# A change to a kernel

A Trainium2 kernel in Tile. Each change is traced through the code before it is run; then its result is given, and at the end why.

## The inputs

From the reference program:

~~~python
D_MODEL = 1024
BATCH = 1
SEQ = 2048
DEPTH = 1
DEC_BATCH = 8
DEC_SEQ = 8
PAST_LEN = 1024
PAGE_SIZE = 128
MIX_WIDTH = D_MODEL
SB_HEADS = 8
SB_HEAD_DIM = (MIX_WIDTH // 2) // SB_HEADS
SB_WIDTH = SB_HEADS * SB_HEAD_DIM
SB_BLOCK = 128
SB_BIAS_HI = -5.0
SB_BIAS_LO = -9.0
DN_HEADS = 4
DN_HEAD_DIM = (MIX_WIDTH - SB_WIDTH) // DN_HEADS
DN_WIDTH = DN_HEADS * DN_HEAD_DIM
DN_CONV = 4
DN_CHUNK = 64
D_FF = 256 * ((8 * D_MODEL // 3 + 255) // 256)
FFN_CONV = 3
NORM_EPS = 1e-6
N_MOD = 6
IN_COLS = 3 * SB_WIDTH + 3 * DN_WIDTH + 2 * DN_HEADS + DN_WIDTH
kernel_name = 'hybrid_stickbreak_gdn_convffn_adaln_step'
~~~

The reference program's inputs, by name, type and shape:

~~~text
x_prompt: float32 [1, 2048, 1024]
x_sample: float32 [8, 8, 1024]
c_prompt: float32 [1, 1024]
c_sample: float32 [8, 1024]
cache_k: float32 [1, 80, 128, 8, 64]
cache_v: float32 [1, 80, 128, 8, 64]
page_table: int32 [8, 8]
state_delta: float32 [1, 8, 4, 128, 128]
state_dn_conv: float32 [1, 8, 3, 1536]
state_ffn_conv: float32 [1, 8, 2, 5632]
w_ada: float32 [1, 1024, 6144]
b_ada: float32 [1, 6144]
g_attn_norm: float32 [1, 1024]
w_in: float32 [1, 1024, 3592]
g_q: float32 [1, 64]
g_k: float32 [1, 64]
sb_bias: float32 [1, 8]
g_sb_out: float32 [1, 64]
w_dn_conv: float32 [1, 4, 1536]
a_log: float32 [1, 4]
dt_bias: float32 [1, 4]
g_dn_out: float32 [1, 128]
w_out: float32 [1, 1024, 1024]
g_ffn_norm: float32 [1, 1024]
w_up: float32 [1, 1024, 5632]
w_ffn_conv: float32 [1, 3, 5632]
w_down: float32 [1, 2816, 1024]
~~~

## The kernel

This version passes the check below. Parts that the changes do not touch are left out, as marked.

~~~python
from contextlib import ExitStack
import concourse.bass as bass
import concourse.tile as tile
from concourse import mybir
from concourse._compat import with_exitstack
from concourse.masks import make_identity
F32 = mybir.dt.float32
F32R = mybir.dt.float32r
I32 = mybir.dt.int32
AF = mybir.ActivationFunctionType
ALU = mybir.AluOpType
AX = mybir.AxisListType
PSUM = bass.MemoryType.PSUM
DRAM = bass.MemoryType.DRAM
D = 1024
KD = D // 128
NP = 2048
NB, NS = 8, 8
T = NP + NB * NS
NT = T // 128 + 1
H, HD = 8, 64
DH, DD = 4, 128
# ... lines 23 to 29 left out
def rows(t):
    return min(128, T - 128 * t)
def bc(ap, shape, dim):
    return ap.unsqueeze(dim).to_broadcast(shape)
# ... lines 34 to 42 left out
):
    nc = tc.nc
    dve, act, pool, pe, sp = nc.vector, nc.scalar, nc.gpsimd, nc.tensor, nc.sync
    xs = [x_prompt[0][128 * t:128 * t + 128, :] for t in range(16)]
# ... lines 47 to 70 left out
    ident = ctile([128, 128], "ident")
# ... lines 72 to 74 left out
    def select(out, in_, pattern, op, fill, base, cm):
        pool.affine_select(out=out, in_=in_, pattern=pattern, compare_op=op,
                           fill=fill, base=base, channel_multiplier=cm)
    def tri(name, n=128, blk=None, cond=None, on=1.0, off=0.0, pl=const):
        m = pl.tile([n, n], F32, name=name)
# ... lines 80 to 85 left out
            select(v, v, [[blk, n // blk], [0, blk]], ALU.is_ge, off, blk - 1, -1)
        return m
    GE, GT = ALU.is_ge, ALU.is_gt
    P_GT_F = (1, -1, 0, GT)
    F_GE_P = (-1, 1, 0, GE)
# ... lines 91 to 114 stand in the diff
    B1 = ctile([128, KD, 9], "B1")
    A2 = ctile([128, KD, 9], "A2")
    B2 = ctile([128, KD, 9], "B2")
    cT = ctile([128, KD, 32], "cT")
    mod12 = ctile([128, 2, 512], "mod12")
    ba = ctile([128, NT, 8], "ba")
    dve.memset(ba, 0.0)
    beta, Gc, eg, neg, es, egl, cc, sk, ssq_q = (
        ctile([128, NT, DH], n) for n in ("beta", "Gc", "eg", "neg", "es", "egl", "cc", "sk", "ssq_q"))
    mhalf = ctile([128, 4], "mhalf")
    pool.memset(mhalf, -0.5)
    egs = ctile([128, NB, DH], "egs")
# ... lines 127 to 132 left out
    def rsqrt(pl, x, n, scale, name):
        k = x.shape[1]
        s = pl.tile([128, 16], F32, name=name + "_s", tag="rsq_s", bufs=4)
        act.activation(s[:n, :k], x, AF.Sqrt, bias=epst[:n], scale=scale)
        r = pl.tile([128, 16], F32, name=name + "_r", tag="rsq_r", bufs=4)
        dve.reciprocal(r[:n, :k], s[:n, :k])
        return r
    def rsqrt_pow(pl, x, n, k, scale, name):
        m = pl.tile([128, 4], F32, name=name + "_m", tag="rsl_m", bufs=3)
        dve.tensor_scalar(out=m[:n, :k], in0=x, scalar1=scale, scalar2=EPS, op0=ALU.mult, op1=ALU.add)
        r = pl.tile([128, 4], F32, name=name + "_r", tag="rsl_r", bufs=3)
# ... lines 144 to 161 stand in the diff
        dve.tensor_tensor(out=md, in0=mp, in1=bada, op=ALU.add)
# ... lines 163 to 169 stand in the diff
                src = tp[:, 32 * c:32 * c + 9]
                if dst is B1 or dst is B2:
                    dve.tensor_copy(dst[:, k, :], src)
                else:
# ... lines 174 to 227 stand in the diff
            for a, b in ((lh, rh), (lh, rl), (ll, rh)):
                pe.matmul(out, lhsT=a(k), rhs=b(k), start=(i == 0), stop=(i == 3 * nk - 1))
                i += 1
    def split_rows(pl, src, nk, n, tag, bufs, rb):
        out = []
        for k in range(nk):
            raw = pl.tile([128, n], F32, name=tag + "r", tag=tag + "r", bufs=rb)
            sp.dma_start(out=raw, in_=src[128 * k:128 * k + 128, :])
            w = pl.tile([128, 2, n], F32R, name=tag, tag=tag, bufs=bufs)
            act.copy(w[:, 0, :], raw)
            dve.tensor_tensor(out=w[:, 1, :], in0=raw, in1=w[:, 0, :], op=ALU.subtract)
            out.append(w)
# ... lines 240 to 275 stand in the diff
            sp.dma_start(out=cdr[0:4, :], in_=w_dn_conv[0][:, cs_])
            sp.dma_start(out=cdr[4:28, :], in_=state_dn_conv[0].rearrange("b i c -> (b i) c")[:, cs_])
            tp = ps1.tile([128, 512], F32, name="tpd", tag="tp", bufs=1)
            for c in range(4):
                pe.transpose(tp[:, 28 * c:28 * c + 28], cdr[:, 128 * c:128 * c + 128], ident[:28, :28])
            dve.tensor_copy(cwd[:, 4 * g:4 * g + 4, :], tp[:, :112].rearrange("p (c r) -> p c r", r=28))
        cst_d = p1a.tile([128, 12, 27], F32, name="cst_d")
        for c2 in range(6):
            w = split_rows(p1, W[:, 1536 + 256 * c2:1792 + 256 * c2], KD, 256, "w", 10, 3)
            for ci in range(2):
# ... lines 286 to 318 stand in the diff
            tp = ps1.tile([128, 512], F32, name="tpo", tag="tp", bufs=1)
            for i in range(4):
                pe.transpose(tp[:27, 128 * i:128 * i + 128], cst_d[:, 4 * c + i, :], ident)
            so = p1a.tile([27, 512], F32, name="so", tag="so", bufs=1)
            act.copy(so, tp[:27, :])
# ... lines 324 to 326 left out
    with tc.tile_pool(name="p1b", bufs=1, side="right", reuse_waits="tile") as p1b:
        ones = p1b.tile([128, 128], F32, name="ones")
        pool.memset(ones, 1.0)
        pen2 = {128: tri("pen2", cond=[F_GE_P], on=0.0, off=-BIG, pl=p1b),
# ... lines 331 to 343 left out
        act.activation(na, na, AF.Ln, bias=1.0)
# ... lines 345 to 358 left out
        for r, c0, c1 in ((128, 0, 16), (64, 16, 17)):
# ... lines 360 to 430 left out
        def ev_qk(g_b, isk, o):
            def f(t, r, ps):
                sq = p1b.tile([128, 256], F32, name="sq", tag="sq", bufs=1)
                act.activation(sq[:r], ps[:r, :256], AF.Square)
                ss = p1b.tile([128, 4], F32, name="ss", tag="ss", bufs=2)
                dve.tensor_reduce(out=ss[:r], in_=sq[:r].rearrange("p (h d) -> p h d", d=HD), axis=AX.X, op=ALU.add)
                rr, _ = rsqrt_pow(p1b, ss[:r], r, 4, 1.0 / HD, "qk")
# ... lines 438 to 458 left out
        def block_inverse(n, load, n_p, store):
# ... lines 460 to 465 left out
            for i in range(1, n):
                pr = p1b.tile([128, 1024], F32, name="pr", tag="pr", bufs=1)[:, :i * i].rearrange("p (a b) -> p a b", b=i)
# ... lines 468 to 472 left out
        def inverse_half(half):
            def load(Ns):
                for tt in range(8):
                    for h in range(DH):
                        p_ = 16 * tt + 4 * h
                        v = sp_s[8 * half + tt, 0:32, 0, 128 * h:128 * h + 32]
                        src = bass.AP(v.tensor, v.offset, [[32 * 2048 + 32, 4], [2048, 32], [1, 32]])
# ... lines 480 to 486 left out
        def inverse_sample():
            def load8(Ns):
                for h in range(DH):
                    v = sp_s[16, 0:8, 0, 128 * h:128 * h + 8]
                    src = bass.AP(v.tensor, v.offset, [[8 * 2048 + 8, 8], [2048, 8], [1, 8]])
# ... lines 492 to 495 left out
        def side():
# ... lines 497 to 511 left out
        todo, slot = side(), [0]
        def extra(t):
            slot[0] += 1
            if slot[0] % 3 == 0:
                next(todo, None)
        for c0, ev in ((1024, ev_v(0)), (1280, ev_v(256)), (512, ev_qk(gk_b, True, 0)), (768, ev_qk(gk_b, True, 256)),
                       (0, ev_qk(gq_b, False, 0)), (256, ev_qk(gq_b, False, 256))):
            tok_chunk(c0, 256, ev, extra)
        for _ in todo:
            pass
    p1.release()
    ps1.release()
    hpool.release()
    at_p = tc.alloc_tile_pool(name="at", bufs=1, side="left", reuse_waits="tile")
    ps3 = tc.alloc_tile_pool(name="atps", bufs=1, space=PSUM, reuse_waits="tile")
    ps2 = tc.alloc_tile_pool(name="dlps", bufs=1, space=PSUM, reuse_waits="tile")
# ... lines 528 to 542 stand in the diff
            for kind, n in ((1, r), (2, 128), (3, 128)):
# ... lines 544 to 550 stand in the diff
            for b in range(4):
                sl = slice(32 * b, 32 * b + 32)
# ... lines 553 to 559 stand in the diff
                for h in range(DH):
                    pe.matmul(qp[f2, h, 0:32], lhsT=Nm[f1, h, f2], rhs=Dm[f1, h, f1], start=True, stop=True,
                              tile_position=(a, a + 32))
                act.copy(rt[f2, :, 0:32], qp[f2, :, 0:32])
            ff = dtile("ff")
            for a in (0, 64):
                f1, f2 = slice(a, a + 32), slice(a + 32, a + 64)
                for h in range(DH):
                    pe.matmul(ff[f1, h, 0:32], lhsT=rt[f2, h, 0:32], rhs=Fm[f2, h, f2], start=True, stop=True,
                              tile_position=(a + 32, a))
                    if a == 0:
                        pe.matmul(ff[f2, h, 0:32], lhsT=Fm[f2, h, f2], rhs=rt[f2, h, 0:32], start=True, stop=True,
                                  tile_position=(a + 32, a + 32))
                dve.tensor_tensor(out=Fm[f1, :, f2], in0=Fm[f1, :, f2], in1=ff[f1, :, 0:32], op=ALU.subtract)
# ... lines 574 to 580 stand in the diff
                          tile_position=(0, 64))
            act.copy(rt2[hi], qp[hi, :, 0:64])
            ff = dtile("ff2")
            for h in range(DH):
                pe.matmul(ff[lo, h, 0:64], lhsT=rt2[hi, h, :], rhs=Fm[hi, h, hi], start=True, stop=True,
                          tile_position=(64, 0))
            dve.tensor_tensor(out=Fm[lo, :, hi], in0=Fm[lo, :, hi], in1=ff[lo, :, 0:64], op=ALU.subtract)
        else:
            Fm = FD[:, 0]
            fsv = fs_s.rearrange("(h b) j i -> b j h i", h=DH)
            for b in range(NB):
# ... lines 592 to 604 left out
                S0 = p2.tile([128, NB, 128], F32, name="S0", tag="S0", bufs=1)
# ... lines 606 to 625 left out
        if t < 16:
# ... lines 627 to 629 left out
            for h in range(DH):
                dve.scalar_tensor_tensor(out=S[:, h, :], in0=S[:, h, :], scalar=egl[:, t, h:h + 1],
                                         in1=sn[:, h, :], op0=ALU.mult, op1=ALU.add)
# ... lines 633 to 635 left out
        for h in range(DH):
            pe.matmul(op[:r, h, :], lhsT=it[:r, h, :r], rhs=vn[:r, h, :], start=True, stop=True)
        dve.tensor_tensor(out=oq[:r], in0=oq[:r], in1=op[:r], op=ALU.add)
        sp.dma_start(out=om_s[tsl, 512:1024], in_=oq[:r].rearrange("p h c -> p (h c)"))
        if t == 16:
# ... lines 641 to 647 stand in the diff
                    sn = dtile("sns")
                    for b in range(4):
                        pe.matmul(sn[:, b, :], lhsT=km[:, 4 * b4 + b, :], rhs=vn[:64, h, :], start=True, stop=True)
                    for b in range(4):
                        j = 4 * b4 + b
                        dve.scalar_tensor_tensor(out=S0[:, j, :], in0=S0[:, j, :], scalar=egs[:, j, h:h + 1],
                                                 in1=sn[:, b, :], op0=ALU.mult, op1=ALU.add)
# ... lines 655 to 660 stand in the diff
                v = at_p.tile([128, 4, 128], F32, name="v", tag="v", bufs=6)
                sp.dma_start(out=v, in_=vp2[gs, 128 * p:128 * p + 128].rearrange("(t p) c -> p t c", p=128))
                VS[g] = v
                QS = []
                for e in range(2):
                    h = 2 * p + e
                    for x, nm in ((0, "kh"), (1, "kl")):
                        t_ = at_p.tile([128, 512], F32R, name=nm, tag=nm, bufs=9)
# ... lines 669 to 671 left out
                    q = at_p.tile([128, 512], F32R, name="q", tag="q", bufs=4)
# ... lines 673 to 677 left out
                for c in range(g, -1, -1):
                    diag = c == g
                    aT = {}
                    for e in range(2):
                        h = 2 * p + e
                        halves = []
                        for i2 in range(2):
                            sg = at_p.tile([128, 2, 512], F32, name="sg", tag="sg", bufs=5)
                            P = at_p.tile([128, 2, 513], F32, name="P", tag="P", bufs=6)
# ... lines 687 to 713 left out
                            last[e, i2] = P
                            halves.append(sg)
                        for kb in range(4):
                            i0 = kb if diag else 0
                            tp = ps3.tile([128, 512], F32, name="tpa", tag="tp", bufs=2)
# ... lines 719 to 725 stand in the diff
                        c0 = 128 * kb if diag else 0
                        for e in range(2):
# ... lines 728 to 733 stand in the diff
                for i in range(4):
                    pe.transpose(tp[:, 128 * i:128 * i + 128], of[:, 128 * i:128 * i + 128], ident)
# ... lines 736 to 744 stand in the diff
        mr = p4.tile([8, 128], F32, name="mr")
        pool.memset(mr, 1.0)
        v = mr.rearrange("p (a b) -> p a b", b=8)
        select(v, v, [[0, 16], [1, 8]], GT, 0.0, 0, -1)
        mh = p4.tile([2, 128], F32, name="mh")
# ... lines 750 to 753 left out
        tp = dtile("tpsm")
        pe.transpose(tp[:, 0, :8], mr, ident[:8, :8])
        pe.transpose(tp[:, 0, 8:10], mh, ident[:2, :2])
# ... lines 757 to 759 left out
        sp.dma_start(out=qsm, in_=qs_s)
        ksm = p4.tile([64, 512], F32, name="ksm")
        sp.dma_start(out=ksm, in_=ks2)
# ... lines 763 to 765 left out
        tp = dtile("tps").rearrange("p a (b c) -> p a b c", b=2)
        for p in range(4):
            pe.transpose(tp[:, p, 0, :], qsm[:, 128 * p:128 * p + 128], ident[:64, :64])
            pe.transpose(tp[:, p, 1, :], ksm[:, 128 * p:128 * p + 128], ident[:64, :64])
# ... lines 770 to 773 left out
        oa = p4.tile([128, NB, HD], F32, name="oa")
        ck = cache_k[0].rearrange("n t h d -> n t (h d)")
        cv = cache_v[0].rearrange("n t h d -> n t (h d)")
        for b in range(NB):
            po = ps2.tile([128, 128], F32, name="pos", tag="d", bufs=3)
            vsm = p4.tile([8, 512], F32, name="vsm", tag="vsm", bufs=1)
# ... lines 780 to 785 stand in the diff
                    vpg = p4.tile([128, 4, 512], F32, name="vpg", tag="vpg", bufs=1)
                    for j in range(4):
                        i = b * NPAGE + 4 * c + j
                        dq_ = sp if b % 2 else pool
                        pg = dq_.value_load(pt[0:1, i:i + 1], min_val=0, max_val=PHYS - 1)
                        kpg = p4.tile([128, 512], F32, name="kpg", tag="kpg", bufs=2)
# ... lines 792 to 794 left out
                        for p in range(4):
                            pe.transpose(tp[:, p, :], kpg[:, 128 * p:128 * p + 128], ident)
                        (act.copy if j % 2 else dve.tensor_copy)(kTb[:, :, 128 * j:128 * j + 128], tp)
                z = ps2.tile([128, 512], F32, name="zs", tag="d", bufs=3)
                for p in range(4):
                    rhs = kTb[:, p, :] if c < 2 else kn[:, p, 8 * b:8 * b + 8]
                    pe.matmul(z[32 * p:32 * p + 32, :n], lhsT=qbd[:, p, b, :], rhs=rhs, start=True, stop=True,
                              tile_position=(0, 32 * p))
# ... lines 803 to 806 left out
                P = p4.tile([128, 513], F32, name="Ps", tag="Ps", bufs=2)
# ... lines 808 to 815 left out
                prev = P
                tp = dtile("tpt")
                aT = p4.tile([128, 4, 128], F32, name="aTs", tag="aTs", bufs=1)
# ... lines 819 to 821 left out
                else:
                    for j in range(4):
                        pe.transpose(tp[:, j, :], sg[:, 128 * j:128 * j + 128], ident)
                    act.copy(aT, tp)
                for j in range(1 if c == 2 else 4):
                    for p in range(4):
# ... lines 828 to 830 left out
                        pe.matmul(po[32 * p:32 * p + 32, :], lhsT=aT[:kk_, j, 32 * p:32 * p + 32], rhs=rhs,
                                  start=(c == 2), stop=(c == 0 and j == 3), tile_position=(0, 32 * p))
            dve.tensor_scalar(out=oa[:, b, :], in0=po[:, 0:64], scalar1=m0[:, 0:1], scalar2=None, op0=ALU.mult)
            dve.scalar_tensor_tensor(out=oa[:, b, :], in0=po[:, 64:128], scalar=m0[:, 1:2], in1=oa[:, b, :],
                                     op0=ALU.mult, op1=ALU.add)
# ... lines 836 to 845 stand in the diff
    def gate_rows(pl, ps, half, r, t):
        g = pl.tile([128, D], F32, name="gt", tag=f"gt{int(t == 16)}", bufs=1)
        for c in range(2):
            row0 = 32 * (c + (0 if half == 0 else 2))
            p_ = ps.tile([128, 512], F32, name="gtp", tag="mm", bufs=4)
            sel = pl.tile([128, 128], F32, name="gsel", tag="gsel", bufs=2)
            if t < 16:
                dve.tensor_copy(sel, ident[:, row0:row0 + 1].to_broadcast([128, 128]))
            else:
                dve.tensor_copy(sel[:, :64].rearrange("p (b t) -> p b t", t=8),
                                bc(ident[:, row0 + 1:row0 + 9], [128, 8, 8], 2))
# ... lines 857 to 866 stand in the diff
            om = p5.tile([128, D], F32, name="om", tag="om", bufs=2)
            sp.dma_start(out=om[:r], in_=om_s[sl, :])
            zg = p5.tile([128, 512], F32, name="zgt", tag="zgt", bufs=2)
            sp.dma_start(out=zg[:r], in_=zg_s[sl, :])
            x = p5.tile([128, D], F32, name="x", tag="x", bufs=3)
            sp.dma_start(out=x[:r], in_=xs[t])
            sq = p5.tile([128, D], F32, name="osq", tag="osq", bufs=2)
            act.activation(sq[:r], om[:r], AF.Square)
            ss = p5.tile([128, 12], F32, name="oss", tag="oss", bufs=2)
            dve.tensor_reduce(out=ss[:r, 0:8], in_=sq[:r, :512].rearrange("p (h d) -> p h d", d=HD), axis=AX.X, op=ALU.add)
            dve.tensor_reduce(out=ss[:r, 8:12], in_=sq[:r, 512:].rearrange("p (h d) -> p h d", d=DD), axis=AX.X, op=ALU.add)
            dve.tensor_scalar(out=ss[:r, 0:8], in0=ss[:r, 0:8], scalar1=1.0 / HD, scalar2=EPS, op0=ALU.mult, op1=ALU.add)
# ... lines 879 to 894 left out
            for c in range(2):
# ... lines 896 to 901 left out
                dve.tensor_tensor(out=ml_[:, 4 * c:4 * c + 4, :r], in0=m32[:, :, :r], in1=mh_[:, 4 * c:4 * c + 4, :r],
                                  op=ALU.subtract)
            return x, mh_, ml_
        def middle(t, x, mh_, ml_):
            r = rows(t)
            sl = slice(128 * t, 128 * t + r)
            g = gtp_ if t < 16 else gts_
            x1 = p5.tile([128, D], F32, name="x1", tag="x1", bufs=2)
            for c in range(2):
                cs_ = slice(512 * c, 512 * c + 512)
                ps = ps5.tile([128, 512], F32, name="omm", tag="mm", bufs=4)
# ... lines 913 to 919 stand in the diff
            r = rows(t)
            sl = slice(128 * t, 128 * t + r)
            sq2 = p5.tile([128, D], F32, name="sq2", tag="osq", bufs=2)
            s2 = p5.tile([128, 1], F32, name="s2", tag="s2", bufs=2)
            act.activation(sq2[:r], x1[:r], AF.Square, accum_out=s2[:r])
            r2 = rsqrt(p5, s2[:r], r, 1.0 / D, "n2")
            xn = p5.tile([128, D], F32, name="xn", tag="xn", bufs=2)
            act.activation(xn[:r], x1[:r], AF.Copy, scale=r2[:r, 0:1])
            h32 = p5.tile([128, KD, 128], F32, name="h32", tag="h32", bufs=2)
            for c in range(2):
# ... lines 930 to 932 left out
                if t < 16:
                    for k in range(4):
                        kk_ = 4 * c + k
                        act.activation(h32[:, kk_, :], tp[:, k, :], AF.Identity, bias=B2[:, kk_, 0:1],
                                       scale=A2[:, kk_, 0:1])
                else:
                    ks_ = slice(4 * c, 4 * c + 4)
                    v = h32[:, ks_, :r].rearrange("p k (b t) -> p k b t", t=NS)
                    dve.tensor_tensor(out=v, in0=tp[:, :, :r].rearrange("p k (b t) -> p k b t", t=NS),
                                      in1=bc(A2[:, ks_, 1:9], [128, 4, NB, NS], 3), op=ALU.mult)
                    dve.tensor_tensor(out=v, in0=v, in1=bc(B2[:, ks_, 1:9], [128, 4, NB, NS], 3), op=ALU.add)
            sp.dma_start(out=h2_s[:, sl].rearrange("(k p) t -> p k t", p=128), in_=h32[:, :, :r])
        f, m = {0: front(0)}, {}
        for t in range(NT + 1):
            if t + 1 < NT:
                f[t + 1] = front(t + 1)
            if t < NT:
# ... lines 950 to 955 stand in the diff
    with tc.tile_pool(name="p7", bufs=1, side="right", reuse_waits="tile") as p7, \
            tc.tile_pool(name="p7ps", bufs=1, space=PSUM, reuse_waits="tile") as ps7:
        def raw7(shape):
            t_ = p7.tile([128, 512], F32, name="raw", tag="raw", bufs=3)
            return t_
        def load_w(j):
            out = []
            wv = w_up[0].rearrange("(k p) (x f) -> p k x f", p=128, x=2)
            for k2 in range(4):
                raw = raw7(None).rearrange("p (k x f) -> p k x f", k=2, x=2)
                for kk_ in range(2):
                    sp.dma_start(out=raw[:, kk_], in_=wv[:, 2 * k2 + kk_, :, 128 * j:128 * j + 128])
# ... lines 968 to 973 left out
        for g, (b0, n) in enumerate(BLK):
            for k in range(KD):
                raw = raw7(None)
# ... lines 977 to 981 left out
        for g in range(11):
            cfr = raw7(None)
            cs_ = slice(512 * g, 512 * g + 512)
# ... lines 985 to 990 left out
        for j in range(NF):
# ... lines 992 to 994 left out
            prev = [None, None]
            for g, (b0, n) in enumerate(BLK):
                npr = min(n, NP - b0)
                res = []
                for i in range(2):
                    c = j + NF * i
                    ps = ps7.tile([128, 512], F32, name="up", tag="up", bufs=6)
                    mm3(ps[:, :n], lambda k: w[k // 2][:, 0, k % 2, i, :], lambda k: w[k // 2][:, 1, k % 2, i, :],
                        lambda k: h2h[g][:, k, :], lambda k: h2l[g][:, k, :], KD)
                    pre = p7.tile([128, 426], F32, name="fpre", tag=f"fpre{i}", bufs=2)
# ... lines 1005 to 1015 left out
                    if npr < n:
                        dve.tensor_copy(cst_f[:, c, 0:2], pre[:, npr:npr + 2])
                        pr = p7.tile([128, NB, 10], F32, name="fprs", tag="fprs", bufs=2)
# ... lines 1019 to 1039 left out
    with tc.tile_pool(name="p8", bufs=1, side="left", reuse_waits="tile") as p8, \
            tc.tile_pool(name="p8ps", bufs=1, space=PSUM, reuse_waits="tile") as ps8:
        gtp_, gts_ = gate_rows(p8, ps8, 1, 128, 0), gate_rows(p8, ps8, 1, 64, 16)
        for c in range(2):
            cs_ = slice(512 * c, 512 * c + 512)
            wds = split_rows(p8, w_down[0][:, cs_], NF, 512, "wd", 24, 4)
            for t in range(NT):
                r = rows(t)
                sl = slice(128 * t, 128 * t + r)
                at = p8.tile([128, NF, 128], F32, name="at", tag="at", bufs=2)
                sp.dma_start(out=at[:, :, :r], in_=act_s[:, sl].rearrange("(k p) t -> p k t", p=128))
                x1 = p8.tile([128, 512], F32, name="x1", tag="x1", bufs=2)
# ... lines 1052 to 1056 left out
                ps = ps8.tile([128, 512], F32, name="dmm", tag="mm", bufs=4)
# ... lines 1058 to 1074 left out
def kernel(**inputs):
    import numpy as _np
    import concourse.bacc as _bacc
    import concourse.tile as _tile
# ... lines 1079 to 1081 left out
    arrays, args = {}, []
    for name in _INS:
        a = _np.ascontiguousarray(inputs[name])
        arrays[f"in_{name}_dram"] = a
        args.append(nc.dram_tensor(f"in_{name}_dram", a.shape, _mybir.dt.from_np(a.dtype), kind="ExternalInput").ap())
# ... lines 1087 to 1093 stand in the diff
~~~

## The check

Each version is built for the chip and then run in the instruction-level simulator with its race detector on. The run must end, and the outputs must be finite and agree with the reference within bounds. A version can fail by a data race, a semaphore race, a deadlock, NaN or inf, wrong values, a read of memory that it has not written, or a refusal by the build. The simulator fills memory that was never written with NaN and refuses most reads of bytes that still belong to an earlier tile. Tile gives a tile its slot at its first write; tiles of one tag take their slots in the order in which the code first writes them, while other ready work may be reordered; a deadlock over slots is found when the kernel is built.

## Change 1, to the kernel above

~~~diff
--- before.py
+++ after.py
@@ -91,24 +91,24 @@
     mask01 = tri("mask01", cond=[P_GT_F])
     gq_b = ctile([128, 64], "gq_b")
     gk_b = ctile([128, 64], "gk_b")
-    sp.dma_start(out=gq_b, in_=g_q[0].partition_broadcast(128))
-    sp.dma_start(out=gk_b, in_=g_k[0].partition_broadcast(128))
+    pool.dma_start(out=gq_b, in_=g_q[0].partition_broadcast(128))
+    pool.dma_start(out=gk_b, in_=g_k[0].partition_broadcast(128))
     act.mul(gq_b, gq_b, HD ** -0.5)
     bias_b = ctile([128, H], "bias_b")
-    sp.dma_start(out=bias_b, in_=sb_bias[0].partition_broadcast(128))
+    pool.dma_start(out=bias_b, in_=sb_bias[0].partition_broadcast(128))
     alog_b = ctile([128, DH], "alog_b")
-    sp.dma_start(out=alog_b, in_=a_log[0].partition_broadcast(128))
+    pool.dma_start(out=alog_b, in_=a_log[0].partition_broadcast(128))
     dtb_b = ctile([128, DH], "dtb_b")
-    sp.dma_start(out=dtb_b, in_=dt_bias[0].partition_broadcast(128))
+    pool.dma_start(out=dtb_b, in_=dt_bias[0].partition_broadcast(128))
     brow = ctile([128, 1], "brow")
     dve.memset(brow, 0.0)
     for h in range(H):
         p0 = 32 * (h // 2) + 8 * (h % 2)
-        sp.dma_start(out=brow[p0:p0 + 8, :], in_=sb_bias[0, h:h + 1].partition_broadcast(8))
+        pool.dma_start(out=brow[p0:p0 + 8, :], in_=sb_bias[0, h:h + 1].partition_broadcast(8))
     gout = ctile([128, 2], "gout")
-    sp.dma_start(out=gout[0:64, 0:1], in_=g_sb_out[0].unsqueeze(1))
-    sp.dma_start(out=gout[64:128, 0:1], in_=g_sb_out[0].unsqueeze(1))
-    sp.dma_start(out=gout[:, 1:2], in_=g_dn_out[0].unsqueeze(1))
+    pool.dma_start(out=gout[0:64, 0:1], in_=g_sb_out[0].unsqueeze(1))
+    pool.dma_start(out=gout[64:128, 0:1], in_=g_sb_out[0].unsqueeze(1))
+    pool.dma_start(out=gout[:, 1:2], in_=g_dn_out[0].unsqueeze(1))
     gnT = ctile([128, 16], "gnT")
     cwd = ctile([128, 12, 28], "cwd")
     A1 = ctile([128, KD, 9], "A1")
@@ -144,18 +144,24 @@
         pool.tensor_tensor(out=r[:n, :k], in0=m[:n, :k], in1=mhalf[:n, :k], op=ALU.pow)
         return r, m
     hpool = tc.alloc_tile_pool(name="hT", bufs=1, side="left", reuse_waits="tile")
-    hh = [hpool.tile([128, KD, min(512, T - 512 * g)], F32R, name=f"hh{g}") for g in range(5)]
-    hl = [hpool.tile([128, KD, min(512, T - 512 * g)], F32R, name=f"hl{g}") for g in range(5)]
-    def mod_rows(pl, ps, j, md, bufs, tag, nb):
-        mp = ps.tile([128, 512], F32, name="mp", tag=tag, bufs=nb)
+    GT_ = [(0, 1, 2, 3), (4, 5, 6), (7, 8, 9), (10, 11, 12), (13, 14, 15, 16)]
+    GB = [(128 * ts[0], sum(rows(t) for t in ts)) for ts in GT_]
+    hh, hl = [], []
+    for g, (b0, n) in enumerate(GB):
+        hh.append(hpool.tile([128, KD, n], F32R, name=f"hh{g}"))
+        hl.append(hpool.tile([128, KD, n], F32R, name=f"hl{g}"))
+    def mod_rows(pl, ps, j, md, tag, bufs):
+        mp = ps.tile([128, 512], F32, name="mp", tag="d", bufs=3)
         for k in range(KD):
-            for c in range(4):
-                n = 4 * j + c
-                wt = pl.tile([128, 512], F32, name="wada", tag="wada", bufs=bufs)
-                sp.dma_start(out=wt, in_=w_ada[0][128 * k:128 * k + 128, 512 * n:512 * n + 512])
-                pe.matmul(mp[32 * c:32 * c + 32, :], lhsT=cT[:, k, :], rhs=wt,
-                          start=(k == 0), stop=(k == KD - 1), tile_position=(0, 32 * c))
-        bada = pl.tile([128, 512], F32, name="bada", tag="bada", bufs=1)
+            for c2 in range(2):
+                wt = pl.tile([128, 1024], F32, name="wada", tag=tag, bufs=bufs)
+                n = 2048 * j + 1024 * c2
+                sp.dma_start(out=wt, in_=w_ada[0][128 * k:128 * k + 128, n:n + 1024])
+                for c1 in range(2):
+                    c = 2 * c2 + c1
+                    pe.matmul(mp[32 * c:32 * c + 32, :], lhsT=cT[:, k, :], rhs=wt[:, 512 * c1:512 * c1 + 512],
+                              start=(k == 0), stop=(k == KD - 1), tile_position=(0, 32 * c))
+        bada = pl.tile([128, 1024], F32, name="bada", tag=tag, bufs=bufs)[:, :512]
         for c in range(4):
             n = 4 * j + c
             sp.dma_start(out=bada[32 * c:32 * c + 32], in_=b_ada[0, 512 * n:512 * n + 512].partition_broadcast(32))
@@ -163,7 +169,7 @@
         want = {0: [(0, B1, 0), (1, B1, 0), (2, A1, 2), (3, A1, 2)],
                 1: [(2, B2, 2), (3, B2, 2)], 2: [(0, A2, 0), (1, A2, 0)]}[j]
         for q in range(4):
-            tp = ps.tile([128, 512], F32, name="tpm", tag=tag, bufs=nb)
+            tp = ps.tile([128, 512], F32, name="tpm", tag="d", bufs=3)
             pe.transpose(tp[:, :128], md[:, 128 * q:128 * q + 128], ident)
             for c, dst, c0 in want:
                 k = 4 * (c - c0) + q
@@ -174,54 +180,8 @@
                     g0 = 0 if dst is A1 else 8
                     dve.tensor_scalar(out=dst[:, k, :], in0=src, scalar1=1.0, scalar2=gnT[:, g0 + k:g0 + k + 1],
                                       op0=ALU.add, op1=ALU.mult)
-    with tc.tile_pool(name="p0", bufs=1, side="right", reuse_waits="tile") as p0, \
-            tc.tile_pool(name="p0ps", bufs=2, space=PSUM) as ps0:
-        craw = p0.tile([9, D], F32, name="craw")
-        sp.dma_start(out=craw[0:1, :], in_=c_prompt)
-        sp.dma_start(out=craw[1:9, :], in_=c_sample)
-        gn = p0.tile([16, 128], F32, name="gn")
-        sp.dma_start(out=gn[0:8, :], in_=g_attn_norm[0].rearrange("(k p) -> k p", p=128))
-        sp.dma_start(out=gn[8:16, :], in_=g_ffn_norm[0].rearrange("(k p) -> k p", p=128))
-        act.activation(craw, craw, AF.Silu)
-        dve.memset(cT, 0.0)
-        tp = ps0.tile([128, 512], F32, name="tpc", tag="tp")
-        for k in range(KD):
-            pe.transpose(tp[:, 9 * k:9 * k + 9], craw[:, 128 * k:128 * k + 128], ident[:9, :9])
-        dve.tensor_copy(cT[:, :, 0:9], tp[:, :72].rearrange("p (k c) -> p k c", c=9))
-        tp = ps0.tile([128, 512], F32, name="tpg", tag="tp")
-        pe.transpose(tp[:, :16], gn, ident[:16, :16])
-        dve.tensor_copy(gnT, tp[:, :16])
-        md0 = p0.tile([128, 512], F32, name="md0")
-        mod_rows(p0, ps0, 0, md0, 8, "mp", 2)
-        for g in range(5):
-            ts = range(4 * g, min(4 * g + 4, NT))
-            xn = []
-            for t in ts:
-                n = rows(t)
-                x = p0.tile([128, D], F32, name="nx", tag="nx", bufs=6)
-                sp.dma_start(out=x[:n], in_=xs[t])
-                junk = p0.tile([128, D], F32, name="nj", tag="nj", bufs=1)
-                ss = p0.tile([128, 1], F32, name="nss", tag="nss", bufs=4)
-                act.activation(junk[:n], x[:n], AF.Square, accum_out=ss[:n])
-                r = rsqrt(p0, ss[:n], n, 1.0 / D, "nr")
-                dve.tensor_scalar(out=x[:n], in0=x[:n], scalar1=r[:n, 0:1], scalar2=None, op0=ALU.mult)
-                xn.append(x)
-            W = sum(rows(t) for t in ts)
-            for k in range(KD):
-                tp = ps0.tile([128, 512], F32, name="ntp", tag="ntp", bufs=3)
-                for i, t in enumerate(ts):
-                    n = rows(t)
-                    pe.transpose(tp[:, 128 * i:128 * i + n], xn[i][:n, 128 * k:128 * k + 128], ident[:n, :n])
-                h32 = p0.tile([128, 512], F32, name="h32", tag="h32", bufs=2)
-                if g < 4:
-                    act.activation(h32[:, :W], tp[:, :W], AF.Identity, bias=B1[:, k, 0:1], scale=A1[:, k, 0:1])
-                else:
-                    v = h32[:, :W].rearrange("p (b t) -> p b t", t=NS)
-                    dve.tensor_tensor(out=v, in0=tp[:, :W].rearrange("p (b t) -> p b t", t=NS),
-                                      in1=bc(A1[:, k, 1:9], [128, NB, NS], 2), op=ALU.mult)
-                    dve.tensor_tensor(out=v, in0=v, in1=bc(B1[:, k, 1:9], [128, NB, NS], 2), op=ALU.add)
-                dve.tensor_copy(hh[g][:, k, :], h32[:, :W])
-                dve.tensor_tensor(out=hl[g][:, k, :], in0=h32[:, :W], in1=hh[g][:, k, :], op=ALU.subtract)
+    p1 = tc.alloc_tile_pool(name="p1", bufs=1, side="right", reuse_waits="tile")
+    ps1 = tc.alloc_tile_pool(name="p1ps", bufs=1, space=PSUM, reuse_waits="tile")
     def mm3(out, lh, ll, rh, rl, nk):
         i = 0
         for k in range(nk):
@@ -240,36 +200,96 @@
         return out
     W = w_in[0]
     def htok(h, t):
-        r = rows(t)
-        return lambda k: h[t // 4][:, k, 128 * (t % 4):128 * (t % 4) + r]
-    FBLK = [(512 * g, min(512, T - 512 * g)) for g in range(5)]
-    p1 = tc.alloc_tile_pool(name="p1", bufs=1, side="right", reuse_waits="tile")
-    ps1 = tc.alloc_tile_pool(name="p1ps", bufs=1, space=PSUM, reuse_waits="tile")
-    def tok_chunk(c0, n, evac, extra=None):
-        w = split_rows(p1, W[:, c0:c0 + n], KD, 260, "w", 10, 3) if n == 260 else \
-            split_rows(p1, W[:, c0:c0 + n], KD, n, "w", 10, 3)
+        g = [i for i, ts in enumerate(GT_) if t in ts][0]
+        o = 128 * t - GB[g][0]
+        return lambda k: h[g][:, k, o:o + rows(t)]
+    def tok_chunk(c0, n, evac, extra=None, before=None):
+        w = split_rows(p1, W[:, c0:c0 + n], KD, n, "w", 10, 3)
         for t in range(NT):
+            if before is not None:
+                before(t)
             r = rows(t)
             ps = ps1.tile([128, 512], F32, name="tm", tag="mm", bufs=4)
             mm3(ps[:r, :n], htok(hh, t), htok(hl, t), lambda k: w[k][:, 0, :], lambda k: w[k][:, 1, :], KD)
             evac(t, r, ps)
             if extra is not None:
                 extra(t)
-    with tc.tile_pool(name="p1a", bufs=1, side="right", reuse_waits="tile") as p1a:
-        def ev_z(c):
+    with tc.tile_pool(name="p0", bufs=1, side="right", reuse_waits="tile") as p0:
+        def big(name):
+            return p0.tile([128, D], F32, name=name, tag="big", bufs=8)
+        craw = big("craw")
+        sp.dma_start(out=craw[0:1, :], in_=c_prompt)
+        sp.dma_start(out=craw[1:9, :], in_=c_sample)
+        def load_x(t):
+            x = big("nx")
+            sp.dma_start(out=x[:rows(t)], in_=xs[t])
+            return x
+        xg = {t: load_x(t) for t in range(4)}
+        gn = p0.tile([16, 128], F32, name="gn")
+        sp.dma_start(out=gn[0:8, :], in_=g_attn_norm[0].rearrange("(k p) -> k p", p=128))
+        sp.dma_start(out=gn[8:16, :], in_=g_ffn_norm[0].rearrange("(k p) -> k p", p=128))
+        act.activation(craw[:9], craw[:9], AF.Silu)
+        dve.memset(cT, 0.0)
+        tp = ps1.tile([128, 512], F32, name="tpc", tag="d", bufs=3)
+        for k in range(KD):
+            pe.transpose(tp[:, 9 * k:9 * k + 9], craw[:9, 128 * k:128 * k + 128], ident[:9, :9])
+        dve.tensor_copy(cT[:, :, 0:9], tp[:, :72].rearrange("p (k c) -> p k c", c=9))
+        tp = ps1.tile([128, 512], F32, name="tpg", tag="d", bufs=3)
+        pe.transpose(tp[:, :16], gn, ident[:16, :16])
+        dve.tensor_copy(gnT, tp[:, :16])
+        def norm_x(t):
+            n, x = rows(t), xg[t]
+            junk = big("nj")
+            ss = p0.tile([128, 1], F32, name="nss", tag="nss", bufs=4)
+            act.activation(junk[:n], x[:n], AF.Square, accum_out=ss[:n])
+            r, _ = rsqrt_pow(p0, ss[:n], n, 1, 1.0 / D, "nr")
+            dve.tensor_scalar(out=x[:n], in0=x[:n], scalar1=r[:n, 0:1], scalar2=None, op0=ALU.mult)
+        for t in range(4):
+            norm_x(t)
+        md0 = big("md0")[:, :512]
+        mod_rows(p0, ps1, 0, md0, "big", 8)
+        def make_h(g):
+            ts, W_ = GT_[g], GB[g][1]
+            for k in range(KD):
+                tp = ps1.tile([128, 512], F32, name="ntp", tag="d", bufs=3)
+                for i, t in enumerate(ts):
+                    n = rows(t)
+                    pe.transpose(tp[:, 128 * i:128 * i + n], xg[t][:n, 128 * k:128 * k + 128], ident[:n, :n])
+                h32 = p0.tile([128, 512], F32, name="h32", tag="h32", bufs=2)
+                w = min(W_, NP - GB[g][0])
+                act.activation(h32[:, :w], tp[:, :w], AF.Identity, bias=B1[:, k, 0:1], scale=A1[:, k, 0:1])
+                if w < W_:
+                    v = h32[:, w:W_].rearrange("p (b t) -> p b t", t=NS)
+                    dve.tensor_tensor(out=v, in0=tp[:, w:W_].rearrange("p (b t) -> p b t", t=NS),
+                                      in1=bc(A1[:, k, 1:9], [128, NB, NS], 2), op=ALU.mult)
+                    dve.tensor_tensor(out=v, in0=v, in1=bc(B1[:, k, 1:9], [128, NB, NS], 2), op=ALU.add)
+                dve.tensor_copy(hh[g][:, k, :], h32[:, :W_])
+                dve.tensor_tensor(out=hl[g][:, k, :], in0=h32[:, :W_], in1=hh[g][:, k, :], op=ALU.subtract)
+        def ev_z(pl, c):
             def f(t, r, ps):
                 o = 8 if c == 0 else 0
                 if c == 0:
                     dve.tensor_copy(ba[:r, t, :], ps[:r, 0:8])
-                y = p1a.tile([128, 260], F32, name="zg", tag="ev", bufs=3)
+                y = pl.tile([128, 260], F32, name="zg", tag="ev", bufs=2)
                 act.activation(y[:r, o:260], ps[:r, o:260], AF.Silu)
                 z0 = 260 * c + o - 8
                 sp.dma_start(out=zg_s[128 * t:128 * t + r, z0:z0 + 260 - o], in_=y[:r, o:260])
             return f
-        for c in (0, 1):
-            tok_chunk(3072 + 260 * c, 260, ev_z(c))
+        def next_group(t):
+            for g, ts in enumerate(GT_):
+                if t == ts[0]:
+                    if g:
+                        for u in ts:
+                            norm_x(u)
+                    make_h(g)
+                    if g < 4:
+                        for u in GT_[g + 1]:
+                            xg[u] = load_x(u)
+        tok_chunk(3072, 260, ev_z(p0, 0), before=next_group)
+    with tc.tile_pool(name="p1a", bufs=1, side="right", reuse_waits="tile") as p1a:
+        tok_chunk(3332, 260, ev_z(p1a, 1))
         for j in (1, 2):
-            mod_rows(p1a, ps1, j, mod12[:, j - 1, :], 6, "d", 3)
+            mod_rows(p1a, ps1, j, mod12[:, j - 1, :], "wada", 3)
         for g in range(3):
             cdr = p1a.tile([28, 512], F32, name="cdr", tag="cdr", bufs=1)
             cs_ = slice(512 * g, 512 * g + 512)
@@ -286,33 +306,32 @@
                 c = 2 * c2 + ci
                 fs = slice(128 * ci, 128 * ci + 128)
                 prev = None
-                for g, (b0, n) in enumerate(FBLK):
+                for g, (b0, n) in enumerate(GB):
+                    npr = min(n, NP - b0)
                     ps = ps1.tile([128, 512], F32, name="fm", tag="mm", bufs=4)
                     mm3(ps[:, :n], lambda k: w[k][:, 0, fs], lambda k: w[k][:, 1, fs],
                         lambda k: hh[g][:, k, :], lambda k: hl[g][:, k, :], KD)
                     out = p1a.tile([128, 512], F32, name="dno", tag="dno", bufs=2)
-                    if g < 4:
-                        pre = p1a.tile([128, 515], F32, name="pre", tag="pre", bufs=2)
-                        if prev is None:
-                            dve.memset(pre[:, 0:3], 0.0)
-                        else:
-                            dve.tensor_copy(pre[:, 0:3], prev[:, 512:515])
-                        act.copy(pre[:, 3:515], ps)
-                        prev = pre
-                        src = lambda i: pre[:, i:i + 512]
-                        dst = out
+                    pre = p1a.tile([128, 515], F32, name="pre", tag="pre", bufs=2)
+                    if prev is None:
+                        dve.memset(pre[:, 0:3], 0.0)
                     else:
-                        dve.tensor_copy(cst_d[:, c, 0:3], prev[:, 512:515])
+                        dve.tensor_copy(pre[:, 0:3], prev[0][:, prev[1]:prev[1] + 3])
+                    act.copy(pre[:, 3:3 + npr], ps[:, :npr])
+                    prev = (pre, npr)
+                    def conv(dst, src):
+                        dve.tensor_scalar(out=dst, in0=src(0), scalar1=cwd[:, c, 0:1], scalar2=None, op0=ALU.mult)
+                        for i in range(1, 4):
+                            dve.scalar_tensor_tensor(out=dst, in0=src(i), scalar=cwd[:, c, i:i + 1],
+                                                     in1=dst, op0=ALU.mult, op1=ALU.add)
+                    conv(out[:, :npr], lambda i: pre[:, i:i + npr])
+                    if npr < n:
+                        dve.tensor_copy(cst_d[:, c, 0:3], pre[:, npr:npr + 3])
                         pr = p1a.tile([128, NB, 11], F32, name="pres", tag="pres", bufs=2)
                         dve.tensor_copy(pr[:, :, 0:3], cwd[:, c, 4:28].rearrange("p (b i) -> p b i", i=3))
-                        act.copy(pr[:, :, 3:11], ps[:, :n].rearrange("p (b t) -> p b t", t=NS))
+                        act.copy(pr[:, :, 3:11], ps[:, npr:n].rearrange("p (b t) -> p b t", t=NS))
                         dve.tensor_copy(cst_d[:, c, 3:27].rearrange("p (b i) -> p b i", i=3), pr[:, :, 8:11])
-                        src = lambda i: pr[:, :, i:i + 8]
-                        dst = out[:, :n].rearrange("p (b t) -> p b t", t=NS)
-                    dve.tensor_scalar(out=dst, in0=src(0), scalar1=cwd[:, c, 0:1], scalar2=None, op0=ALU.mult)
-                    for i in range(1, 4):
-                        dve.scalar_tensor_tensor(out=dst, in0=src(i), scalar=cwd[:, c, i:i + 1],
-                                                 in1=dst, op0=ALU.mult, op1=ALU.add)
+                        conv(out[:, npr:n].rearrange("p (b t) -> p b t", t=NS), lambda i: pr[:, :, i:i + 8])
                     act.activation(out[:, :n], out[:, :n], AF.Silu)
                     sp.dma_start(out=dn_s[128 * c:128 * c + 128, b0:b0 + n], in_=out[:, :n])
         for c in range(3):
@@ -528,15 +547,16 @@
     def dtile(name):
         return ps2.tile([128, DH, 128], F32, name=name, tag="d", bufs=3)
     p2 = tc.alloc_tile_pool(name="p2", bufs=1, side="right", reuse_waits="tile")
+    p4 = tc.alloc_tile_pool(name="p4", bufs=1, side="right", reuse_waits="tile")
     S = p2.tile([128, DH, 128], F32, name="S")
     dve.memset(S, 0.0)
     def stage2(t):
         r = rows(t)
         tsl = slice(128 * t, 128 * t + r)
-        dT = p2.tile([128, 2, DH, 128], F32, name="dT", tag="dT", bufs=2)
+        dT = p2.tile([128, 2, DH, 128], F32, name="dT", tag="dT", bufs=1)
         sp.dma_start(out=dT[:, :, :, :r].rearrange("p a h t -> p (a h) t"),
                      in_=dn_s[0:1024, tsl].rearrange("(c p) t -> p c t", p=128))
-        s_ = p2.tile([128, 4, DH, 128], F32, name="s_", tag="s_", bufs=2)
+        s_ = p2.tile([128, 4, DH, 128], F32, name="s_", tag="s_", bufs=1)
         if r == 128:
             sp.dma_start(out=s_.rearrange("p k h c -> p k (h c)"), in_=sp_s[t])
         else:
@@ -544,7 +564,7 @@
                 sp.dma_start(out=s_[:r, kind, :, :n],
                              in_=sp_s[t, :r, kind, :].rearrange("p (h c) -> p h c", h=DH)[:, :, :n])
         Nm, it, kd, bv = (s_[:, i] for i in range(4))
-        FD = p2.tile([128, 2, DH, 128], F32, name="FD", tag="FD", bufs=2)
+        FD = p2.tile([128, 2, DH, 128], F32, name="FD", tag="FD", bufs=1)
         pool.memset(FD[:r, :, :, :r], 0.0)
         if r == 128:
             fdv = fd_s.rearrange("x (t h b) j i -> x t b j h i", h=DH, b=4)
@@ -553,7 +573,7 @@
                 for x in range(2):
                     sp.dma_start(out=FD[sl, x, :, sl], in_=fdv[x, t, b])
             Fm, Dm = FD[:, 0], FD[:, 1]
-            rt = p2.tile([128, DH, 64], F32, name="rt", tag="rt", bufs=2)
+            rt = p2.tile([128, DH, 64], F32, name="rt", tag="rt", bufs=1)
             qp = dtile("qp")
             for a in (0, 64):
                 f1, f2 = slice(a, a + 32), slice(a + 32, a + 64)
@@ -574,7 +594,7 @@
                 if a == 0:
                     dve.tensor_tensor(out=Dm[f2, :, f1], in0=Dm[f2, :, f1], in1=ff[f2, :, 0:32], op=ALU.subtract)
             lo, hi = slice(0, 64), slice(64, 128)
-            rt2 = p2.tile([128, DH, 64], F32, name="rt2", tag="rt", bufs=2)
+            rt2 = p2.tile([128, DH, 64], F32, name="rt2", tag="rt", bufs=1)
             qp = dtile("qp2")
             for h in range(DH):
                 pe.matmul(qp[hi, h, 0:64], lhsT=Nm[lo, h, hi], rhs=Dm[lo, h, lo], start=True, stop=True,
@@ -641,7 +661,7 @@
             for h in range(DH):
                 S0 = p2.tile([128, NB, 128], F32, name="S0", tag="S0", bufs=1)
                 sp.dma_start(out=S0, in_=state_delta[0][:, h].rearrange("b d e -> d b e"))
-                km = p2.tile([64, NB, 128], F32, name="km", tag="s_", bufs=2, padded_shape=[128, 16, 128])
+                km = p2.tile([64, NB, 128], F32, name="km", tag="s_", bufs=1, padded_shape=[128, 16, 128])
                 dve.tensor_tensor(out=km, in0=bc(kd[:64, h, :], [64, NB, 128], 1),
                                   in1=bc(bmask, [64, NB, 128], 2), op=ALU.mult)
                 for b4 in range(2):
@@ -655,6 +675,7 @@
                 sp.dma_start(out=ds_sample[0][:, h].rearrange("b d e -> d b e"), in_=S0)
     def attention():
         for p in range(4):
+            yield "pair", p
             KS, VS = {}, {}
             for g in range(4):
                 gs = slice(512 * g, 512 * g + 512)
@@ -719,7 +740,7 @@
                             for i in range(i0, 4):
                                 pe.transpose(tp[:, 128 * i:128 * i + 128],
                                              halves[i // 2][:, i % 2, 128 * kb:128 * kb + 128], ident)
-                            a_ = at_p.tile([128, 512], F32, name="aT", tag="aT", bufs=10)
+                            a_ = at_p.tile([128, 512], F32, name="aT", tag="aT", bufs=8)
                             act.copy(a_[:, 128 * i0:], tp[:, 128 * i0:])
                             aT[e, kb] = a_
                     for kb in range(4):
@@ -728,6 +749,7 @@
                             pe.matmul(po[64 * e:64 * e + 64, c0:], lhsT=VS[c][:, kb, 64 * e:64 * e + 64],
                                       rhs=aT[e, kb][:, c0:], start=(diag and kb == 0), stop=(c == 0 and kb == 3),
                                       tile_position=(0, 64 * e))
+                    yield "unit", (c == g)
                 of = at_p.tile([128, 512], F32, name="of", tag="of", bufs=1)
                 act.copy(of, po)
                 tp = ps3.tile([128, 512], F32, name="tpo", tag="tp", bufs=2)
@@ -736,9 +758,6 @@
                 ob = at_p.tile([128, 4, 128], F32, name="ob", tag="ob", bufs=1)
                 dve.tensor_copy(ob, tp.rearrange("p (a b) -> p a b", a=4))
                 sp.dma_start(out=om_s[gs, 128 * p:128 * p + 128].rearrange("(t p) c -> p t c", p=128), in_=ob)
-    for t in range(NT):
-        stage2(t)
-    p2.release()
     def sample_attention(p4):
         pt = p4.tile([1, 64], I32, name="pt")
         sp.dma_start(out=pt, in_=page_table.rearrange("(o b) n -> o (b n)", o=1))
@@ -780,6 +799,7 @@
             sp.dma_start(out=vsm, in_=vs2[8 * b:8 * b + 8, :])
             prev = None
             for c in (2, 1, 0):
+                yield
                 n = 8 if c == 2 else 512
                 if c < 2:
                     kTb = p4.tile([128, 4, 512], F32, name="kTb", tag="kTb", bufs=1)
@@ -836,10 +856,38 @@
         for h in range(H):
             p0_ = 32 * (h // 2) + 8 * (h % 2)
             sp.dma_start(out=om_s[NP:T, 64 * h:64 * h + 64].rearrange("(b t) d -> t b d", t=8), in_=oa[p0_:p0_ + 8])
-    p4 = tc.alloc_tile_pool(name="p4", bufs=1, side="right", reuse_waits="tile")
-    sample_attention(p4)
-    p4.release()
-    attention()
+    def delta():
+        for t in range(NT):
+            stage2(t)
+            yield
+    fill = [[delta(), NT, 0], [sample_attention(p4), 3 * NB + 1, 0]]
+    done, total = 0, 30 * 0.9
+    for what, x in attention():
+        if what == "unit":
+            done += 0.6 if x else 1.0
+            for f in fill:
+                while f[0] is not None and f[2] < f[1] * done / total:
+                    f[2] += 1
+                    if next(f[0], f) is f:
+                        f[0] = None
+        elif x == 3:
+            for f in fill:
+                if f[0] is not None:
+                    for _ in f[0]:
+                        pass
+            p4.release()
+            p2.release()
+            p5w = tc.alloc_tile_pool(name="p5w", bufs=1, side="right", reuse_waits="tile")
+            wos = []
+            for k in range(KD):
+                w = p5w.tile([128, 2, D], F32R, name="wo", tag="wo", bufs=8)
+                for c in range(2):
+                    raw = p5w.tile([128, 512], F32, name="wor", tag="wor", bufs=2)
+                    sp.dma_start(out=raw, in_=w_out[0][128 * k:128 * k + 128, 512 * c:512 * c + 512])
+                    act.copy(w[:, 0, 512 * c:512 * c + 512], raw)
+                    dve.tensor_tensor(out=w[:, 1, 512 * c:512 * c + 512], in0=raw, in1=w[:, 0, 512 * c:512 * c + 512],
+                                      op=ALU.subtract)
+                wos.append(w)
     at_p.release()
     ps2.release()
     ps3.release()
@@ -857,10 +905,9 @@
             pe.matmul(p_[:r], lhsT=sel[:, :r], rhs=mod12[:, half, :], start=True, stop=True)
             act.copy(g[:r, 512 * c:512 * c + 512], p_[:r])
         return g
-    with tc.tile_pool(name="p5", bufs=1, side="right", reuse_waits="tile") as p5, \
+    with tc.tile_pool(name="p5", bufs=1, side="left", reuse_waits="tile") as p5, \
             tc.tile_pool(name="p5ps", bufs=1, space=PSUM, reuse_waits="tile") as ps5:
         gtp_, gts_ = gate_rows(p5, ps5, 0, 128, 0), gate_rows(p5, ps5, 0, 64, 16)
-        wos = split_rows(p5, w_out[0], KD, D, "wo", 8, 2)
         def front(t):
             r = rows(t)
             sl = slice(128 * t, 128 * t + r)
@@ -913,7 +960,7 @@
                 mm3(ps[:r], lambda k: mh_[:, k, :r], lambda k: ml_[:, k, :r],
                     lambda k: wos[k][:, 0, cs_], lambda k: wos[k][:, 1, cs_], KD)
                 dve.tensor_tensor(out=x1[:r, cs_], in0=ps[:r], in1=g[:r, cs_], op=ALU.mult)
-                pool.tensor_tensor(out=x1[:r, cs_], in0=x1[:r, cs_], in1=x[:r, cs_], op=ALU.add)
+                dve.tensor_tensor(out=x1[:r, cs_], in0=x1[:r, cs_], in1=x[:r, cs_], op=ALU.add)
             sp.dma_start(out=x1_s[sl, :], in_=x1[:r])
             return x1
         def back(t, x1):
@@ -950,6 +997,7 @@
                 m[t] = middle(t, *f.pop(t))
             if t > 0:
                 back(t - 1, m.pop(t - 1))
+    p5w.release()
     h2pool = tc.alloc_tile_pool(name="h2T", bufs=1, side="left", reuse_waits="tile")
     h2h = [h2pool.tile([128, KD, n], F32R, name=f"h2h{g}") for g, (b0, n) in enumerate(BLK)]
     h2l = [h2pool.tile([128, KD, n], F32R, name=f"h2l{g}") for g, (b0, n) in enumerate(BLK)]
@@ -1087,7 +1135,7 @@
     for i, (shape, dtype) in enumerate(_OUTS):
         dt = _mybir.dt.from_np(_np.dtype(dtype))
         args.append(nc.dram_tensor(f"out_{i}_dram", shape, dt, kind="ExternalOutput").ap())
-    with _tile.TileContext(nc) as tc:
+    with _tile.TileContext(nc, schedule_with_timeline_sim=True) as tc:
         hybrid_step(tc, *args)
     r = _run(nc, [arrays], core_ids=[0])
     return tuple(r.results[0][f"out_{i}_dram"] for i in range(len(_OUTS)))
~~~

### Trace

1. The diff in order.
 - Constant loads (`gq_b` to `gout`) move from `sp` to `pool`.
 - `hh`/`hl` are regrouped by `GT_`/`GB`. `mod_rows` loads 1024 columns per tile, its `bada` shares the weight tag, and its PSUM tag is "d".
 - The old p0 phase goes. `p1`/`ps1` open earlier, and a new p0 with tag "big" (8 slots) runs inside `tok_chunk` through `before`.
 - `ev_z` takes a pool. The conv loop walks `GB` and carries `prev=(pre,npr)`.
 - `p4` opens beside `p2`. In `p2`, tags "dT", "s_", "FD" and "rt" drop from 2 slots to 1, and `km` on tag "s_" also says 1.
 - `attention` and `sample_attention` become generators, "aT" drops from 10 to 8, and `delta()` wraps `stage2`. The driver interleaves them and later loads `wos` in `p5w`.
 - `p5` goes to the left, one add moves from `pool` to `dve`, `p5w.release()` is added, and the context gets `schedule_with_timeline_sim=True`.

2. Constant loads. `gq_b` is written by a Pool DMA and then read by `act.mul(gq_b, gq_b, HD ** -0.5)`. Source and destination are both F32, in DRAM and SBUF. The Trainium skill's DMA page gives simple loads to Sync and ties only transpose to SP/ACT, so these copies are legal on GpSimd. Each has a tracked consumer, so the change of issuer leaves dependencies with Tile.

3. Groups. `rows` is 128 for t<16 and 64 for t=16. `GB` is (0,512), (512,384), (896,384), (1280,384), (1664,448), and 1664+448=2112=T. For t=16, `htok` gives g=4 and o=2048-1664=384, so it reads 384:448. For t=8, g=2 and o=1024-896=128. All are in range.

4. `mod_rows`. For j=0, c2=1, n is 1024, and c1=0 gives c=2, the same columns as 512*2. Four column tiles accumulate into partitions 0, 32, 64 and 96 of one bank, each with its own `start` at k=0. Do these clear one another? No: the PSUM page's zero region is bank × quadrant, and each c has its own quadrant. `bada` is four loads covering 128 partitions of `[:, :512]`, so `md` is fully written.

5. "big" slots. First writes run: craw, nx0..nx3, four nj, 16 wada, bada, md0. Although `big("md0")` is called before the wada tiles, its first write is the add after them, so it takes its slot last. Meanwhile nx0..3 hold four slots and the rest cycle through four. From group 1, three or four nx live beside one nj and the next loads: at g=3, three nx finish while four load, 7 nx, and one nj beside them makes 8, the slots of the tag. No cycle forms.

6. `norm_x` and `make_h`. `rsqrt_pow(p0, ss[:n], n, 1, ...)` writes m[:n,:1] and reads `mhalf[:n,:1]`, set by the memset of -0.5; all are in SBUF, so Pool may read them. For g=4, w=min(448, 2048-1664)=384. The tail 384:448 is 8 by 8 and is filled by the transpose of t=16 at 128*3. The `act.activation` covers 0:384 and the two DVE ops cover 384:448, so `h32[:, :448]` is whole before the copy. `tpc`, `tpg`, `ntp`, `mp` and `tpm` all use "d" with 3 slots; with "mm" 4 and "tp" 1 that is 8 banks.

7. `ev_z`. c=0 stores 252 columns at 0, and c=1 stores 260 columns at 252, ending at 512. The weights are 3072:3332 and 3332:3592, and IN_COLS is 3592. This agrees.

8. Space in the p0 phase, in bytes per partition. hpool is 135168. p1 is 10·2080 + 3·1056 = 23968. p0 is 32768+4096+512+128+2112+192 = 39808. The subtotal is 198944. Printed constants come to about 12700, for about 211600 against about 208 KiB. Some constant lines are left out, so the total cannot be closed; the printed part fits.

9. Conv loop. g=0: `memset pre[:,0:3]`, copy 512 columns to 3:515. g=1: copies prev[512:515], the last three, then 384 columns at 3:387. g=4: npr=384, `cst_d` takes pre[384:387], its last three inputs, and the sample part is ps[384:448]. `conv` is called within the trip, so its lambdas see the current `pre`. Output 0:448 is fully written.

10. `stage2` slots, first trips. t=0: `s_` takes the one "s_" slot, and `Nm, it, kd, bv` are views of it. t=1's `s_` waits until the last read of t=0's `it` in `pe.matmul(op[:r, h, :], lhsT=it[:r, h, :r], ...)`. That read comes earlier in code, so this only serialises. "rt": `rt` is last read by the `ff` matmuls, before `act.copy(rt2[hi], ...)`, so one slot is enough. "dT" and "FD" have one printed tile each per trip.

11. `stage2` at t=16. Does every "s_" tile still find a slot? After `op`, the branch `if t == 16:` runs over h:
 `km = p2.tile([64, NB, 128], ..., tag="s_", bufs=1, padded_shape=[128, 16, 128])`
 `dve.tensor_tensor(out=km, in0=bc(kd[:64, h, :], [64, NB, 128], 1), ...)`
 The padded size is 16·128·4=8192 bytes, exactly that of `s_`, and the pool and tag are the same. The multiply is `km`'s first write, so it needs the slot. The slot belongs to t=16's `s_`, whose release depends on all its accessors. One accessor is this same multiply, through `kd = s_[:, 2]`; further ones are the multiplies of h=1,2,3. The instruction needs a slot that is freed only after the instruction itself has run.

12. Could anything break that cycle? With two slots before, `s_` sat in one and `km` cycled in the other. Now both printed calls say `bufs=1`. No printed line rebinds `kd` between the unpacking and the `km` write; lines 592-604, 606-625 and 633-635 are left out, and the printed code rests on the view of `s_`. Reordering other ready work does not help, since the wait is of one instruction on itself.

13. Does the driver reach t=16? Units add 4·0.6+6=8.4 per pair, so 25.2 after three pairs. Delta's threshold is 17·25.2/27=15.87, so 16 steps (t=0..15) have run. At ("pair", 3) the drain loop `for _ in f[0]: pass` runs the seventeenth, t=16. The multiply is therefore always traced.

14. Remaining places. In the sample generator, `po` on "d" stays live across yields, leaving two slots for `stage2`; printed pairs such as `qp` then `ff` need one at a time, but left-out lines prevent a full count. `p4` then `p2` release in stack order. `p5w` holds 8·8192+2·2048=69632 bytes beside `at_p`. `wos[k][:, 0, cs_]` is written for both c before `middle` reads it. The `x1` add on `dve` has both inputs in SBUF, which is legal. The full at+p2+p4 space sum cannot be formed from the printed lines.

15. Weighing. The self-wait on tag "s_" at t=16 holds on every schedule and is met while slots are assigned during the build. The possible faults (space in the p0 phase and in the at+p2+p4 phase, the "d" count) are unproved. The forecast is a deadlock over the single "s_" slot: `km` cannot take it while `kd` is still being read to fill `km`.

Verdict before the run: it deadlocks (chance of passing: 4 in 100).

### Result

The version deadlocked.

~~~text
DeadlockException: Deadlock detected!
Tile km_17988 (needed by I-17989, InstTensorTensor from kernel.py::665) is waiting for a slot of tag 's_' of pool 'p2' (bufs=1); all of that tag's slots are held by s__17898.
Tile kpg_18125 (needed by I-18126, InstDMACopy from kernel.py::812) is waiting for a slot of tag 'kpg' (without tag= or offset=, a tile's tag is its name) of pool 'p4' (bufs=2); all of that tag's slots are held by kpg_18089, kpg_18107.
Tile S0_18009 (needed by I-18010, InstDMACopy from kernel.py::663) is waiting for a slot of tag 'S0' (without tag= or offset=, a tile's tag is its name) of pool 'p2' (bufs=1); all of that tag's slots are held by S0_17986.
Tile gsel_19692 (needed by I-19693, InstTensorCopy from kernel.py::903) is waiting for a slot of tag 'gsel' (without tag= or offset=, a tile's tag is its name) of pool 'p5' (bufs=2); all of that tag's slots are held by gsel_19681, gsel_19686.
Tile om_19837 (needed by I-19838, InstDMACopy from kernel.py::915) is waiting for a slot of tag 'om' (without tag= or offset=, a tile's tag is its name) of pool 'p5' (bufs=2); all of that tag's slots are held by om_19701, om_19741.
Tile x_19966 (needed by I-19967, InstDMACopy from kernel.py::919) is waiting for a slot of tag 'x' (without tag= or offset=, a tile's tag is its name) of pool 'p5' (bufs=3); all of that tag's slots are held by x_19705, x_19745, x_19841.
Tile zgt_20089 (needed by I-20090, InstDMACopy from kernel.py::917) is waiting for a slot of tag 'zgt' (without tag= or offset=, a tile's tag is its name) of pool 'p5' (bufs=2); all of that tag's slots are held by zgt_19839, zgt_19964.
If the tiles on a line above must be live at the same time, raise bufs= for their tag or give some of them another tag.
  line 1138, in kernel: with _tile.TileContext(nc, schedule_with_timeline_sim=True) as tc:
~~~

## Trying a fix

Steps 10 to 12 found this fault: km_17988, needed by I-17989, waits for the single 's_' slot of pool 'p2', held by s__17898, which I-17989 reads through `kd`. The kpg, S0, gsel, om, x and zgt waits likely follow. Equally sized "FD" is likely idle by then.

~~~diff
--- before.py
+++ after.py
@@ -662,5 +662,5 @@
                 S0 = p2.tile([128, NB, 128], F32, name="S0", tag="S0", bufs=1)
                 sp.dma_start(out=S0, in_=state_delta[0][:, h].rearrange("b d e -> d b e"))
-                km = p2.tile([64, NB, 128], F32, name="km", tag="s_", bufs=1, padded_shape=[128, 16, 128])
+                km = p2.tile([64, NB, 128], F32, name="km", tag="FD", bufs=1)
                 dve.tensor_tensor(out=km, in0=bc(kd[:64, h, :], [64, NB, 128], 1),
                                   in1=bc(bmask, [64, NB, 128], 2), op=ALU.mult)
~~~

`km` needs 8·128·4 = 4096 bytes per partition, and `FD` has 2·4·128·4 = 4096, so no space is added. `s_` can now stay live through all four `kd` reads, while each `km` is released after its matmuls. The risk is a left-out read of `Fm` after `km` at t=16, though the solve likely ends before `op`. A second fault in the interleaving or in the new first phase may also show. The chance is good, not certain. Chance of passing: 77 in 100.

The patched version passed the check.

The run passes, so the patch builds without a deadlock and its outputs agree with the reference; the patched version was not run on a chip. It cures the fault and keeps every reduced slot count. The try guessed, from left-out lines, that "FD" is idle by then; the pass shows only that this tag's waits can be met. The first `km` now waits for the last use of `FD` at t=16.

## Why change 1 failed

Tile gives a tile its slot at its first write and frees the slot only after all accessors of the tile that holds it. An instruction that needs a slot for its output must therefore not read or write, even through a view, the tile in the only slot. The rule is Tile's. Before the change, `bufs=2` protected these lines: `s_` kept one slot and `km` used the other.

On a chip. The build stops while the instructions are being ordered, so no program exists and nothing reaches a chip.

The trace in hindsight. The forecast of a deadlock was right. Steps 11 to 13 decided it and hold. Steps 8, 12 and 14 touched left-out lines and said so. The doubt about the "d" count was not settled by the failing build. The patched version differs from it only in `km`'s tag and padding, and meets no such fault in the check.

To carry over. When a change lowers `bufs` on a tag that several tiles share, check for each tile's first write whether that instruction, or a later one that must follow it, still reads or writes the tile holding the last slot, through views as well.
